# A change to a kernel

A Trainium2 kernel in raw Bass. Each change is traced through the code before it is run; then its result is given, and at the end why.

## The inputs

From the reference program:

~~~python
D_MODEL = 1024
BATCH = 1
SEQ = 256
DEPTH = 2
DEC_BATCH = 8
DEC_SEQ = 1
PAST_LEN = 1024
PAGE_SIZE = 128
BRANCH_W = D_MODEL // 2
HEAD_DIM = 64
ROPE_THETA = 500000.0
EPS = 1e-6
NEG = -1e30
FORCE = 1e9
Q_BLOCK = 128
HG_HEADS = 4
HG_K = BRANCH_W // HG_HEADS
HG_V = BRANCH_W // HG_HEADS
HG_CHUNK = 64
DSA_HEADS = BRANCH_W // HEAD_DIM
DSA_KV_HEADS = 2
IDX_HEADS = 8
IDX_DIM = 64
DSA_TOPK = 256
NSA_HEADS = BRANCH_W // HEAD_DIM
NSA_KV_HEADS = 2
CMP_BLOCK = 32
CMP_STRIDE = 16
CMP_HIDDEN = HEAD_DIM
SEL_BLOCK = 64
SEL_TOPN = 16
WINDOW = 512
DSA_KV_W = DSA_KV_HEADS * HEAD_DIM
NSA_KV_W = NSA_KV_HEADS * HEAD_DIM
IN_SPLITS = (
    HG_HEADS * HG_K, HG_HEADS * HG_K, HG_HEADS * HG_V, BRANCH_W,
    DSA_HEADS * HEAD_DIM, DSA_KV_W, DSA_KV_W, IDX_HEADS * IDX_DIM, IDX_DIM, IDX_HEADS, BRANCH_W,
    NSA_HEADS * HEAD_DIM, NSA_KV_W, NSA_KV_W, NSA_KV_W, NSA_KV_W, NSA_KV_W, NSA_KV_W, NSA_HEADS * 3, BRANCH_W,
    D_MODEL, D_MODEL, D_MODEL,
)
def setup_inputs(seed: int = 0) -> dict:
    key = jax.random.key(seed)
    ks = jax.random.split(key, 20)
    nrm = lambda k, shape, scale: scale * jax.random.normal(k, shape, jnp.float32)
    n_pages = PAST_LEN // PAGE_SIZE
    n_used = DEC_BATCH * n_pages
    n_phys = n_used + (n_used + 3) // 4
    page_table = jax.random.permutation(ks[2], n_phys)[:n_used].reshape(DEC_BATCH, n_pages).astype(jnp.int32)
    wc = min(WINDOW, PAST_LEN)
    return {
        'x_prompt': nrm(ks[0], (BATCH, SEQ, D_MODEL), 1.0),
        'x_sample': nrm(ks[1], (DEC_BATCH, DEC_SEQ, D_MODEL), 1.0),
        'cache_kv': nrm(ks[3], (DEPTH, n_phys, PAGE_SIZE, CACHE_W), 1.0),
        'page_table': page_table,
        'state_win': nrm(ks[4], (DEPTH, DEC_BATCH, wc, WIN_W), 1.0),
        'state_hgrn': nrm(ks[5], (DEPTH, DEC_BATCH, HG_HEADS, HG_K, HG_V), 0.3),
        'norm_g': 1.0 + nrm(ks[6], (DEPTH, D_MODEL), 0.02),
        'w_in': nrm(ks[7], (DEPTH, D_MODEL, IN_COLS), D_MODEL ** -0.5),
        'hgrn_lb_logits': nrm(ks[8], (DEPTH, HG_HEADS * HG_K), 0.5),
        'hgrn_onorm_g': 1.0 + nrm(ks[9], (DEPTH, HG_HEADS * HG_V), 0.02),
        'dsa_qk_norm_g': 1.0 + nrm(ks[10], (DEPTH, 2, HEAD_DIM), 0.02),
        'dsa_idx_k_norm_g': 1.0 + nrm(ks[11], (DEPTH, IDX_DIM), 0.02),
        'nsa_qk_norm_g': 1.0 + nrm(ks[12], (DEPTH, 4, HEAD_DIM), 0.02),
        'nsa_cmp_pe': nrm(ks[13], (DEPTH, 2, CMP_BLOCK, HEAD_DIM), 0.1),
        'nsa_cmp_w1': nrm(ks[14], (DEPTH, 2, CMP_BLOCK * HEAD_DIM, CMP_HIDDEN), (CMP_BLOCK * HEAD_DIM) ** -0.5),
        'nsa_cmp_b1': nrm(ks[15], (DEPTH, 2, CMP_HIDDEN), 0.01),
        'nsa_cmp_w2': nrm(ks[16], (DEPTH, 2, CMP_HIDDEN, HEAD_DIM), CMP_HIDDEN ** -0.5),
        'w_branch': nrm(ks[17], (DEPTH, 3, BRANCH_W, D_MODEL), BRANCH_W ** -0.5),
        'w_out': nrm(ks[18], (DEPTH, D_MODEL, D_MODEL), D_MODEL ** -0.5),
    }
def setup_inputs(seed=0):
    import zlib
    import numpy as np
    out = dict(_drawn_inputs(seed))
    spreads = {}
    factors = {'hgrn_onorm_g': 5.776,
     'dsa_qk_norm_g': 7.088,
     'dsa_idx_k_norm_g': 6.094,
     'nsa_qk_norm_g': 4.405,
     'nsa_cmp_pe': 5.228,
     'nsa_cmp_b1': 43.758}
    for name, (base, spread) in spreads.items():
        noise = np.random.default_rng([zlib.crc32(name.encode()), seed]).standard_normal(out[name].shape)
        drawn = base * np.exp(spread * noise) if base else spread * noise
        out[name] = jnp.asarray(drawn.astype(out[name].dtype))
    for name, factor in factors.items():
        out[name] = (out[name] * factor).astype(out[name].dtype)
    return out
~~~

## The kernel

This version passes the check below. Parts that the changes do not touch are left out, as marked.

~~~python
import numpy as np
import concourse.bass as bass
from concourse import mybir
from contextlib import ExitStack
F32 = mybir.dt.float32
I32 = mybir.dt.int32
ALU = mybir.AluOpType
ACT = mybir.ActivationFunctionType
AXX = mybir.AxisListType.X
D = 1024
LP = 256
NS = 8
LT = LP + NS
# ... lines 14 to 19 left out
NH = 8
KD = D // 128
# ... lines 22 to 32 left out
ROWS = NS * NH
# ... lines 34 to 38 left out
NPAIR = NS // 2
# ... lines 40 to 49 left out
SLABS = [
# ... lines 51 to 61 left out
    ("hq1", [(C_HQ + 256, 256)], [("T", Z_HQ + 2, 0, 128), ("T", Z_HQ + 3, 128, 128)]),
# ... lines 63 to 75 left out
BACK = ["hf0", "hf1", "hq0", "hq1", "hi0", "hi1"]
GATES = ["g00", "g01", "g10", "g11", "g20", "g21"]
GATE_JOBS = [(n, j) for n in GATES for j in range(2)]
GATE_SLABS = [(f"m{_a}{i}", "mix", _a, i) for _a in range(3) for i in range(4)]
GATE_SLABS += [(f"b{_a}{i}", "branch", _a, i) for _a in range(3) for i in range(2)]
NMIX = 3 * KD
# ... lines 82 to 105 left out
for _n, _kind, _a, _i in GATE_SLABS + OUT_SLABS:
    LAST_USE[_n] = {"mix": f"m {8 * _a + 2 * _i + 1}", "branch": f"b {_a} {4 * _i + 3}",
# ... lines 108 to 121 left out
def constants():
# ... lines 123 to 151 left out
    c["seq_rows"][:] = p[:, None] % 32 == np.arange(ROWS)[None, :] // NH
    c["own_32"][:] = p[:, None] % 32 == np.arange(NS)[None, :]
    c["own_s"][:] = p[:, None] % ROWS // NH == np.arange(NS)[None, :]
# ... lines 155 to 233 left out
def branch_gate_rows():
    m = np.zeros((4, 32, 3, 4, 128), np.float32)
    for h in range(NH):
# ... lines 237 to 239 left out
def hybrid_step(nc, x_cols, pages_kv, page_table, state_win, win_k, win_v, state_hgrn, weights, small_w, cmp_w1,
                const, gate_rows, y_cols, z_keys, z_vals, p_hgrn, s_win, s_hgrn):
    ctx = ExitStack()
    with ctx:
# ... lines 244 to 249 left out
        xT = sb("xT", [128, KD, LT])
# ... lines 251 to 255 left out
        QC = sb("QC", [128, 2, NS * (ROWS + NH)])
# ... lines 257 to 277 left out
        spare = sb("spare", [128, 1])
        epsb = sb("epsb", [128, 1])
# ... lines 280 to 307 left out
        iwD = at(19528, NS, NH)[0:NS]
        iwP = at(19592, 2, NH)
# ... lines 310 to 313 left out
        S = at(14112, NS, 4, 128)
# ... lines 315 to 324 left out
        SC = at(25888, 2, NH, NCP)
# ... lines 326 to 331 left out
        PTC = at(20480, NH, LP)
# ... lines 333 to 350 left out
        PTcx = w1_flat[0:NCS, 0:NS * (ROWS + NH)]
# ... lines 352 to 355 left out
        in_w1 = w1_flat[:, NS * (ROWS + NH):NS * (ROWS + NH) + 5 * LT]
# ... lines 357 to 361 left out
        mT = at(6336, KD, LT)
# ... lines 363 to 374 left out
        ps = ctx.enter_context(nc.psum_tensor("ps", [128, 8, 512], F32))
# ... lines 376 to 386 left out
            def mark(self, step):
                assert self.steps[self.done % len(self.steps)] == step, (step, self.steps, self.done)
                self.done += 1
                return 1
# ... lines 391 to 403 left out
        nx_v = Steps("nx_v", [f"x {k}" for k in range(KD)])
# ... lines 405 to 416 left out
        pidx_p = Steps("pidx_p", ["iw"] + [f"dot {h}" for h in range(NH)])
        pidx_a = Steps("pidx_a", ["iw"] + [f"relu {h}" for h in range(NH)])
        pidx_v = Steps("pidx_v", [f"acc {h}" for h in range(NH)] + ["mask"])
        sidx_v = Steps("sidx_v", ["qf", "iwd", "iws", "new", "flat", "left out"])
# ... lines 421 to 429 left out
        mx_p = Steps("mx_p", [f"m {n}" for n in range(NMIX)])
        mx_a = Steps("mx_a", [f"m {n}" for n in range(NMIX)])
# ... lines 432 to 446 left out
        dc_a = Steps("dc_a", ["hb 0"] + sum([[f"hid {p}", f"c {p}", f"hb {p + 1}"] for p in range(NPAIR - 2)], [])
                     + ["hid 2", "c 2", "scores", "hb 3", "hid 3", "c 3", "e cmp", "t cmp", "e w", "e", "PT"])
        dx_p = Steps("dx_p", [f"x {k}" for k in range(2)])
        ga_p = Steps("ga_p", [f"b {a} {d}" for a in range(3) for d in range(KD)] + [f"o {i}" for i in range(KD)])
        ga_a = Steps("ga_a", [f"sg {a}" for a in range(3)])
        ga_v = Steps("ga_v", [f"b {a} {d}" for a in range(3) for d in range(KD)])
# ... lines 453 to 477 left out
        def queries_of(a, s):
            o = s * (ROWS + NH) - s % NPAIR * NH
            return QC[:, a, o:o + 32]
        def page_numbers(engine, odd, seqs=range(NS)):
# ... lines 482 to 492 left out
        def load_keys(engine, l, u, odd, pages, sequences=(0, 1)):
# ... lines 494 to 512 left out
        def _(sp):
            def x_columns(i):
                sp.dma_start(xT[:, 2 * i:2 * i + 2, :], x_cols[:, 2 * i:2 * i + 2, :]).then_inc(x_in[i], 16)
            x_columns(0)
            for l in range(DEPTH):
                l1 = bass.ds(l, 1)
                def send(name):
                    slot = SLOT_AT[name][0]
                    at_ = STREAM.index(name)
                    if l and at_ < NSLOT:
                        sp.wait_ge(ga_p.sem, ga_p(l - 1, LAST_USE[LAST_IN_SLOT[slot]]))
                    if at_ >= NSLOT:
# ... lines 525 to 529 left out
                        else:
                            sp.wait_ge(ga_p.sem, ga_p(l, LAST_USE[old]))
# ... lines 532 to 617 left out
            for i in range(KD):
                sp.wait_ge(nx_v.sem, nx_v(DEPTH - 1, f"x {i}"))
                sp.dma_start(y_cols[:, i, :], xT[:, i, :]).then_inc(y_out, 16)
# ... lines 621 to 692 left out
        def _(pe):
# ... lines 694 to 704 left out
            for l in range(DEPTH):
                def project(name, only=None):
# ... lines 707 to 711 left out
                    for j, job in enumerate(jobs):
# ... lines 713 to 717 left out
                        if n < 4:
                            if l:
                                pe.wait_ge(nx_v.sem, nx_v(l - 1, f"x {4 + n}"))
# ... lines 721 to 764 left out
                for name in FRONT:
                    if name in SLAB_OF:
                        project(name)
                    else:
                        group(name)
                project("hf0")
                group("ss nq")
                project("hf1")
                project("hq0", 0)
                pe.wait_ge(grp_v.sem, grp_v(l, "zr nq"))
                for t in range(3):
                    n = 128 if t < 2 else NS
                    cols = slice(t * 128, t * 128 + n)
                    for i, z in enumerate((Z_DV, Z_NSV, Z_NWV)):
                        last = nc.tensor.transpose(ps[0:n, 2 + t, 128 * i:128 * i + 128], Z[:, z, cols], ident)
                last.then_inc(rows_p.sem, rows_p.mark("rows"))
                project("hq0", 1)
                pe.wait_ge(rows_a.sem, rows_a(l, "rows"))
                for t in range(2):
                    last = nc.tensor.transpose(ps[:, 2, t * NH:t * NH + NH], Z[0:NH, Z_IW, t * 128:t * 128 + 128], ident[0:NH, 0:NH])
                last.then_inc(pidx_p.sem, pidx_p.mark("iw"))
                def dots(n):
                    if n >= 2:
                        pe.wait_ge(pidx_a.sem, pidx_a(l, f"relu {n - 2}"))
                    h = HEADS[n]
                    r, j, bank = halves[h // 4], h % 4, 4 + n % 2
                    mm(ps[:, bank, 0:128], Z[r, Z_IQ + j, 0:128], Z[r, Z_IK, 0:128], start=True, stop=True)
                    mm(ps[:, bank, 128:384], Z[r, Z_IQ + j, 128:256], Z[r, Z_IK, 0:256], start=True, stop=True)\
                        .then_inc(pidx_p.sem, pidx_p.mark(f"dot {n}"))
                def key_scores(pair):
                    for i in range(2):
                        pe.wait_ge(ik_in[pair][i], (l + 1) * NPG * 16)
                    for i, h2 in enumerate(halves):
                        last = mm(ps[h2, 6, :], QI[:, pair * ROWS:(pair + 1) * ROWS], ikT[:, pair, i * 512:i * 512 + 512],
                                  start=(pair == 0), stop=(pair == 3))
                    last.then_inc(skey_p.sem, skey_p.mark(f"dot {pair}"))
                dots(0)
                dots(1)
                pe.wait_ge(sidx_v.sem, sidx_v(l, "iwd"))
                iwd = iwD.rearrange("p s h -> p (s h)")
                mm(ps[0:NS, 3, 0:64], ones[0:NS, 0:NS], iwd, start=True, stop=True)
                mm(ps[0:NS, 3, 64:128], Z[0:HD, Z_IK, seq_cols], QF[0:HD, 0, :], start=True, stop=True)
                for h2 in halves:
                    last = mm(ps[h2, 6, 0:NS], iwd, ones[0:NS, 0:NS], start=True, stop=True)
# ... lines 809 to 824 stand in the diff
                key_scores(2)
                project("hi1", 0)
                key_scores(3)
                project("hi1", 1)
                gates = iter(GATE_JOBS)
                mixes = iter(range(NMIX))
                def arrived(name):
                    slot, use, dmas = SLOT_AT[name]
                    pe.wait_ge(slab_in[slot], (l * SLOT_DMAS[slot] + dmas) * 16)
                    return slab_view(name)
                def mix(bank, after=None):
                    n = next(mixes)
                    if after is not None:
                        pe.wait_ge(mx_a.sem, mx_a(l, f"m {after}"))
                    a, d = n // KD, n % KD
                    v = arrived(f"m{a}{d // 2}")
                    for k in range(KD):
                        last = mm(ps[:, bank, 0:LT], v[:, k, (d % 2) * 128:(d % 2) * 128 + 128], hT[:, k, :], start=(k == 0), stop=(k == KD - 1))
                    last.then_inc(mx_p.sem, mx_p.mark(f"m {n}"))
                def mixed(n):
                    pe.wait_ge(mx_a.sem, mx_a(l, f"m {n}"))
                Zq = Z[:, Z_HQ:Z_HQ + 4, :]
                pe.wait_ge(hg_v.sem, hg_v(l, "f"))
                for t in range(2):
                    for h in range(4):
                        last = mm(ps[:, 2 + t, h * 128:h * 128 + 128], kT[:, h, t * 128:t * 128 + 128], Zq[:, h, t * 128:t * 128 + 128], start=True, stop=True)
                last.then_inc(hg_p.sem, hg_p.mark("a diag"))
                pe.wait_ge(sidx_a.sem, sidx_a(l, "relu"))
                for q in range(4):
                    h2 = halves[q // 2]
                    last = mm(ps[eight[q], 7, 0:NQ], iwS[h2], RI[h2, (q % 2) * NQ:(q % 2) * NQ + NQ], start=True, stop=True)
                last.then_inc(sidx_p.sem, sidx_p.mark("flat"))
                for i in range(8):
# ... lines 858 to 871 left out
                    project(*next(gates))
                project(*next(gates))
                pe.wait_ge(hg_v.sem, hg_v(l, "a 6"))
                pe.wait_ge(sidx_v.sem, sidx_v(l, "flat"))
# ... lines 876 to 883 left out
                project(*next(gates))
# ... lines 885 to 893 left out
                project(*next(gates))
# ... lines 895 to 904 left out
                project(*next(gates))
# ... lines 906 to 922 left out
                mix(0)
# ... lines 924 to 940 left out
                mixed(0)
# ... lines 942 to 944 left out
                mix(6)
                mix(7)
                mix(6, after=1)
                for a in range(3):
                    for t in range(2):
                        for g in range(2):
                            pe.wait_ge(at_v.sem, at_v(l, f"n {a}{t}{g}"))
                            if a and t == 0:
                                mixed(3 + 2 * a)
# ... lines 954 to 958 left out
                    for t in range(2):
# ... lines 960 to 964 left out
                        else:
                            mixed(3)
# ... lines 967 to 970 left out
                    if a < 2:
                        pe.wait_ge(at_v.sem, at_v(l, f"ev {a}0"))
                        mix(6)
                        pe.wait_ge(at_v.sem, at_v(l, f"s {a + 1}01"))
                        mix(0)
# ... lines 976 to 981 left out
                mix(2)
# ... lines 983 to 986 left out
                mix(3)
# ... lines 988 to 993 left out
                mix(2, after=8)
                mix(3, after=9)
                mix(2, after=10)
                mixed(12)
                pe.wait_ge(cp_v.sem, cp_v(l, "n"))
                for t in range(2):
                    for h in range(NH):
                        last = nc.tensor.transpose(ps[0:NCP, h // 2, (h % 2) * 256 + t * 128:(h % 2) * 256 + t * 128 + 128], SC[:, t, h, :], ident)
                last.then_inc(cp_p.sem, cp_p.mark("t"))
                mix(7)
                pe.wait_ge(cp_a.sem, cp_a(l, "t"))
                for t in range(2):
                    for g, r in enumerate(halves):
                        if g and t:
                            mixed(13)
# ... lines 1009 to 1012 left out
                for c in range(3):
# ... lines 1014 to 1022 left out
                    if c < 2:
                        mix(6 + c)
                    else:
                        mix(6, after=14)
# ... lines 1027 to 1037 left out
                               start=(p == 0), stop=(p == NPAIR - 1))
                def compress(u):
                    p, hf = u // 2, u % 2
                    if hf == 0 and p >= 2:
                        pe.wait_ge(dc_a.sem, dc_a(l, f"c {p - 2}"))
                    blocks = KB[u % 4].rearrange("p e i c -> p (e i) c")
                    out = ps[:, 6 + p % 2, :].rearrange("p (e v x) -> p v e x", e=2, v=2)
                    for kv in range(2):
                        for t in range(ST):
                            o = K_CMP + (kv * ST + t) * 2 * NPB8
                            last = mm(out[:, kv, :, 64 * hf:64 * hf + 64], w1[:, kv, t, :], blocks[:, :, o:o + 2 * NPB8],
                                      start=(t == 0), stop=(t == ST - 1))
                    last.then_inc(pg_p.sem, pg_p.mark(f"u {u}"))
                def compressed(p):
                    pe.wait_ge(dc_a.sem, dc_a(l, f"hid {p}"))
                    b = 6 + p % 2
                    mm(ps[:, b, 0:2 * NCS], w2[:, 0, :], hid[:, 0, :, :], start=True, stop=True)
                    for e in range(2):
                        last = mm(ps[0:NCS, b, 128 + 128 * e:256 + 128 * e], hid[:, 1, e, :], w2[:, 1, :], start=True, stop=True)
                    last.then_inc(dc_p.sem, dc_p.mark(f"w {p}"))
                for u in range(NUNIT):
                    for i in range(2):
                        pe.wait_ge(page_in[u % 4][i], (l * 2 + u // 4 + 1) * 64)
                    if u == 0:
                        pe.wait_ge(cp_v.sem, cp_v(l, "gb 2"))
                        mixed(16)
                    page_scores(u)
                    if u % 2:
                        window_scores(u // 2)
                    compress(u)
                    if u >= 2 and u % 2 == 0:
                        compressed(u // 2 - 1)
                for a, (h, c) in enumerate(((halves[0], 0), (halves[1], 0), (halves[0], NS))):
# ... lines 1071 to 1082 stand in the diff
                    last = mm(ps[0:ROWS, 3, 0:NCS], QC[:, 1, b * ROWS:(b + 1) * ROWS], ckd[:, b, :], start=(b == 0), stop=(b == NS - 1))
                last.then_inc(dc_p.sem, dc_p.mark("s cmp"))
                mix(6, after=17)
                pe.wait_ge(dc_v.sem, dc_v(l, "n cmp"))
                nc.tensor.transpose(ps[0:NCS, 4, 0:ROWS], sc4[0:ROWS, 0:NCS], ident[0:ROWS, 0:ROWS]).then_inc(dc_p.sem, dc_p.mark("t cmp"))
                pe.wait_ge(dc_a.sem, dc_a(l, "t cmp"))
                mm(ps[halves[1], 3, 0:NSEL], PTc[0:NCS, :], K("cover", NCS), start=True, stop=True).then_inc(dc_p.sem, dc_p.mark("imp"))
                pe.wait_ge(dc_v.sem, dc_v(l, "ptx cmp"))
                for b in range(NS):
                    mm(ps[0:ROWS, 7, 0:128], PTcx[:, b * ROWS:(b + 1) * ROWS], CV[0:NCS, b, :], start=(b == 0), stop=(b == NS - 1))
                pe.wait_ge(dc_v.sem, dc_v(l, "imp"))
                mm(ps[halves[1], 3, 0:NSEL], K("group_sum")[halves[1], :], dr[halves[1], 0:NSEL], start=True, stop=True)\
                    .then_inc(dc_p.sem, dc_p.mark("group imp"))
                mix(6, after=18)
                mix(5)
                mixed(19)
                pe.wait_ge(dc_v.sem, dc_v(l, "new p"))
                for i in range(8):
                    nc.tensor.transpose(ps[:, 2 + 4 * (i // 4), (i % 4) * 128:(i % 4) * 128 + 128], SS[:, i * 128:i * 128 + 128], ident)
                for i in range(4):
                    nc.tensor.transpose(ps[:, 4, i * ROWS:(i + 1) * ROWS], SW[0:ROWS, i * 128:i * 128 + 128], ident[0:ROWS, 0:ROWS])
                nc.tensor.transpose(ps[0:NS, 4, 256:384], dr[:, 24:24 + NS], ident)
                nc.tensor.transpose(ps[0:NS, 4, 384:448], dr[0:ROWS, 32:32 + NS], ident[0:ROWS, 0:ROWS]).then_inc(dc_p.sem, dc_p.mark("PT"))
                mix(3)
                pe.wait_ge(dc_a.sem, dc_a(l, "PT"))
                for b in range(NS):
                    for a in range(3):
                        mm(ps[eight[b % 4], 4 * (b // 4) + a, 0:128], pn8[:, a * ROWS + b * NH:a * ROWS + (b + 1) * NH], vn[:, a, :],
                           start=True, stop=False)
                pe.wait_ge(v_in[0], (l + 1) * NS * 4 * 16)
                pe.wait_ge(v_in[1], (l + 1) * NS * 5 * 16)
                for k in range(2):
                    for i in range(NPG):
                        for a in range(2):
                            for q in range(4):
                                b = 4 * k + q
                                mm(ps[eight[q], 4 * k + a, 0:128], PTd[:, 2 * i + a, b * NH:(b + 1) * NH], V[:, b, i, a, :],
                                   start=False, stop=i == NPG - 1)
                    for i in range(4):
                        for q in range(4):
                            b = 4 * k + q
                            last = mm(ps[eight[q], 4 * k + 2, 0:128], PTd[:, 2 * NPG + i, b * NH:(b + 1) * NH], Vw[:, b, i, :], start=False, stop=i == 3)
                    last.then_inc(dx_p.sem, dx_p.mark(f"x {k}"))
                mix(3, after=21)
                pe.wait_ge(dc_v.sem, dc_v(l, "scaled"))
                for k in range(2):
                    for a in range(3):
                        nc.tensor.transpose(ps[:, 6 + k, a * 128:a * 128 + 96 + NH], so[all4, k, a * 128:a * 128 + 128], ident[all4, all4])
                last = nc.tensor.transpose(ps[:, 6, 384:384 + ROWS], soc, ident[0:ROWS, 0:ROWS])
                last.then_inc(dc_p.sem, dc_p.mark("oT"))
                mix(5)
                for a in range(3):
                    if a == 1:
                        pe.wait_ge(dc_v.sem, dc_v(l, "ev"))
                    for i in range(2):
                        v = arrived(f"b{a}{i}")
                        for dd in range(4):
                            d = 4 * i + dd
                            if a == 0 and d == 3:
                                mixed(22)
                            if a or d >= 4:
                                pe.wait_ge(ga_v.sem, ga_v(l, f"b {a} {d - 4}" if d >= 4 else f"b {a - 1} {d + 4}"))
# ... lines 1145 to 1157 stand in the diff
        taken = float(np.float32(TAKEN))
        @block.scalar
        def _(act):
            A = nc.scalar.activation
            def copy(out, in_, scale=1.0):
                return A(out, in_, ACT.Copy, scale=scale)
            def silu_gates(a):
                y = Y[:, a].rearrange("p a j t -> p (a j t)")
                A(y, y, ACT.Silu)
            act.sem_inc(proj_free, 2)
            small_loads(nc.scalar, 0)
            act.wait_ge(init_done, 2)
            for l in range(DEPTH):
                A(spare[:, :], epsb[:, :], ACT.Ln)
                for k in range(KD):
                    if l == 0:
                        act.wait_ge(x_in[k // 2], 16)
                    else:
                        act.wait_ge(nx_v.sem, nx_v(l - 1, f"x {k}"))
                    A(SQX[:, k, :], xT[:, k, :], ACT.Square).then_inc(norm_a.sem, norm_a.mark(f"sq {k}"))
                act.wait_ge(norm_p.sem, norm_p(l, "sum"))
                A(rstd, ps[:, 7, 0:LT], ACT.Ln, scale=1.0 / D, bias=epsb[:, :])
                act.drain()
                A(rstd, rstd, ACT.Exp, scale=-0.5).then_inc(norm_a.sem, norm_a.mark("rstd"))
                act.sem_inc(proj_free, 4)
                if l == 0:
                    act.wait_ge(lb_v, 1)
                    A(lbl[:, 0:DEPTH, :], lbl[:, 0:DEPTH, :], ACT.Exp).then_inc(lb_a, 1)
                def evacuate(name, only=None):
                    for j, job in enumerate(SLAB_OF[name][2]):
                        if only not in (None, j):
                            continue
                        n = JOB_AT[name, j]
                        act.wait_ge(proj_ready, l * NJOB + (n + 1))
                        src = ps[0:min(job[3], 128), n % 2, 0:LT]
                        if job[0] == "F":
                            A(fT[:, job[1], :], src, ACT.Sigmoid)
                            A(kT[:, job[1], :], src, ACT.Sigmoid, scale=-1.0).then_inc(proj_free, 1)
# ... lines 1196 to 1201 left out
                        if name == "ikw":
                            b, i, _ = SQUARES[Z_IK]
                            for h in halves:
                                copy(Z[h, Z_IK, :], ps[0:HD, n % 2, 0:LT])
                                A(SQ[b][h, i, :], ps[0:HD, n % 2, 0:LT], ACT.Square)
# ... lines 1207 to 1211 left out
                        if job[1] in SQUARES and job[0] == "T":
                            b, i, group = SQUARES[job[1]]
                            copy(Z[:, job[1], :], src)
                            A(SQ[b][:, i, :], src, ACT.Square).then_inc(proj_free, 1)
# ... lines 1216 to 1218 left out
                        if job[0] == "T":
                            A(Z[0:job[3], job[1], :], src, ACT.Silu if name[:2] == "hq" else ACT.Copy).then_inc(proj_free, 1)
# ... lines 1221 to 1223 left out
                def roots(name):
                    n = GROUPS[name][1]
                    act.wait_ge(grp_p.sem, grp_p(l, f"ss {name}"))
                    act.wait_ge(grp_v.sem, grp_v(l, f"zr {BEFORE[name]}"))
                    A(T1[:, 0:n, :], ps[:, 2:2 + n, 0:LT], ACT.Ln, bias=epsb[:, :])
                    act.drain()
                    A(T1[:, 0:n, :], T1[:, 0:n, :], ACT.Exp, scale=-0.5).then_inc(grp_a.sem, grp_a.mark(f"rs {name}"))
                for name in FRONT[2:]:
                    if name in SLAB_OF:
                        evacuate(name)
                    elif name[:2] == "ss":
                        roots(name[3:])
                evacuate("hf0")
                roots("nq")
                evacuate("hf1")
                evacuate("hq0", 0)
                act.wait_ge(rows_p.sem, rows_p(l, "rows"))
                for t in range(3):
                    n = 128 if t < 2 else NS
                    copy(vrow[0:n, t, :], ps[0:n, 2 + t, 0:384])
                act.drain().then_inc(rows_a.sem, rows_a.mark("rows"))
                evacuate("hq0", 1)
                act.wait_ge(pidx_p.sem, pidx_p(l, "iw"))
                copy(iwP, ps[:, 2, 0:2 * NH].rearrange("p (t h) -> p t h", t=2), IW_SCALE).then_inc(pidx_a.sem, pidx_a.mark("iw"))
                act.wait_ge(sidx_p.sem, sidx_p(l, "iwb"))
                copy(iwB[0:NS, :], ps[0:NS, 3, 0:64], IW_SCALE)
                A(i2, ps[0:NS, 3, 64:128], ACT.Relu)
                act.drain().then_inc(sidx_a.sem, sidx_a.mark("new"))
                def relus(n):
                    act.wait_ge(pidx_p.sem, pidx_p(l, f"dot {n}"))
                    if n >= 2:
                        act.wait_ge(pidx_v.sem, pidx_v(l, f"acc {n - 2}"))
# ... lines 1256 to 1267 stand in the diff
                evacuate("hi0")
                DE = (E_, D_)
                act.wait_ge(hg_v.sem, hg_v(l, "d 0"))
                A(E_, E_, ACT.Exp).then_inc(hg_a.sem, hg_a.mark("e 0"))
                evacuate("hi1", 0)
                act.wait_ge(skey_p.sem, skey_p(l, "dot 3"))
                A(RI, ps[:, 6, :], ACT.Relu).then_inc(sidx_a.sem, sidx_a.mark("relu"))
                evacuate("hi1", 1)
                gates = iter(GATE_JOBS)
                mixes = iter(range(NMIX))
                def take(bank, func=ACT.Copy):
                    n = next(mixes)
                    act.wait_ge(mx_p.sem, mx_p(l, f"m {n}"))
                    if n == 0:
                        act.wait_ge(rows_out, l * 32 + 32)
                    A(mix_at[n], ps[:, bank, 0:LT], func).then_inc(mx_a.sem, mx_a.mark(f"m {n}"))
                for i in range(1, 9):
                    act.wait_ge(hg_v.sem, hg_v(l, f"d {i}"))
                    A(DE[i % 2], DE[i % 2], ACT.Exp).then_inc(hg_a.sem, hg_a.mark(f"e {i}"))
                    evacuate(*next(gates))
                act.wait_ge(hg_p.sem, hg_p(l, "a 7"))
                copy(AT[:, 2, :, :], ps[:, 6, :].rearrange("p (h t) -> p h t", h=4)).then_inc(hg_a.sem, hg_a.mark("far"))
                evacuate(*next(gates))
                act.wait_ge(hg_p.sem, hg_p(l, "o"))
                for t in range(2):
                    last = copy(HO[:, :, t * 128:t * 128 + 128], ps[:, 6 + t, :].rearrange("p (h t) -> p h t", h=4))
                last.then_inc(hg_a.sem, hg_a.mark("o"))
                evacuate(*next(gates))
                act.wait_ge(hg_p.sem, hg_p(l, "kfT"))
                copy(M_[:, 1, :].rearrange("p (b c) -> p b c", b=2), ps[:, 2:4, :]).then_inc(hg_a.sem, hg_a.mark("kfT"))
                act.wait_ge(hg_p.sem, hg_p(l, "kd"))
                copy(HK[all4], ps[all4, 5, 0:128]).then_inc(hg_a.sem, hg_a.mark("kd"))
                evacuate(*next(gates))
                act.wait_ge(hg_p.sem, hg_p(l, "sfin"))
                copy(cb[:, :, 0:128], ps[:, 4, :].rearrange("p (h v) -> p h v", h=4)).then_inc(hg_a.sem, hg_a.mark("sfin"))
                evacuate(*next(gates))
                act.drain()
                silu_gates(slice(0, 2))
                act.wait_ge(hg_p.sem, hg_p(l, "od"))
                copy(od[all4], ps[all4, 5, 128:256]).then_inc(hg_a.sem, hg_a.mark("od"))
                act.wait_ge(hg_p.sem, hg_p(l, "odT"))
# ... lines 1309 to 1314 stand in the diff
                A(hsq[:, 0:2, :], ps[:, 4:6, 0:352], ACT.Ln, scale=1.0 / 128, bias=epsb[:, :])
                A(hsq[:, 2, :], ps[:, 1, 0:352], ACT.Ln, scale=1.0 / 128, bias=epsb[:, :]).then_inc(hg_a.sem, hg_a.mark("ln ss"))
                act.drain()
                A(HSQ, HSQ, ACT.Exp, scale=-0.5).then_inc(hg_a.sem, hg_a.mark("rs"))
                def exps(a):
                    for t, g in GH:
                        act.wait_ge(at_v.sem, at_v(l, f"s {a}{t}{g}"))
                        x = SX[t][:, g, :].rearrange("p (j s) -> p j s", j=4)
                        c = 8 * t + 4 * g
                        for j in range(4):
                            A(x[:, j, :], x[:, j, :], ACT.Exp, scale=-1.0, bias=st[:, c + j:c + j + 1], accum_out=sa[:, c + j:c + j + 1])
                        act.drain().then_inc(at_a.sem, at_a.mark(f"e {a}{t}{g}"))
                        if a == 0 and (t, g) != (0, 0):
                            take((6, 7, 6)[2 * t + g - 1])
                        if a and t:
                            take((6, 0)[g])
                exps(0)
                for a in range(3):
                    for t, g in GH:
                        act.wait_ge(at_p.sem, at_p(l, f"t {a}{t}{g}"))
                        if a:
                            act.wait_ge(at_p.sem, at_p(l, f"o {a - 1}{t}"))
                        elif t:
                            act.wait_ge(hs_out, l * 16 + 16)
                        else:
                            act.wait_ge(hg_out, l * 16 + 16)
                        b, n = ((g, 1), (2 + 2 * g, 2))[t]
                        copy(PT[t][:, g, :].rearrange("p (b c) -> p b c", b=n), ps[:, b:b + n, :]).then_inc(at_a.sem, at_a.mark(f"pt {a}{t}{g}"))
                    if a < 2:
                        exps(a + 1)
                act.wait_ge(cp_p.sem, cp_p(l, "h"))
                copy(hB[0:HD], ps[HD:128, 0:2, 1:18])
                copy(hB[HD:128], ps[0:HD, 0:2, 18:35]).then_inc(cp_a.sem, cp_a.mark("hb"))
                silu_gates(slice(2, 3))
                act.wait_ge(cp_v.sem, cp_v(l, "sum"))
                for kv in range(2):
                    last = A(hidP[:, kv, 0:NCP], hS[:, kv, 0:NCP], ACT.Silu, bias=hbias[:, kv:kv + 1])
# ... lines 1352 to 1359 left out
                A(SC, SC, ACT.Exp).then_inc(cp_a.sem, cp_a.mark("e"))
                for q in range(4):
                    last = A(nbs[32 * q:32 * q + 24, :], Z[32:56, Z_IW, :], ACT.Exp, scale=-1.0)
# ... lines 1363 to 1376 left out
                def shift(p):
# ... lines 1378 to 1380 left out
                    copy(hb[hi], pair_blocks(p, lo)[:, :, 0:NCS, 1]).then_inc(dc_a.sem, dc_a.mark(f"hb {p}"))
                def hidden(p):
                    act.wait_ge(dc_v.sem, dc_v(l, f"sum {p}"))
                    x = hs.rearrange("p (e v) n -> p v e n", e=2)
                    for kv in range(2):
                        last = A(hid[:, kv], x[:, kv], ACT.Silu, bias=hbias[:, kv:kv + 1])
                    last.then_inc(dc_a.sem, dc_a.mark(f"hid {p}"))
                def take_compressed(p):
                    act.wait_ge(dc_p.sem, dc_p(l, f"w {p}"))
                    copy(ckd.rearrange("p (e q) n -> p q e n", e=2)[:, p], ps[:, 6 + p % 2, 0:2 * NCS].rearrange("p (e n) -> p e n", e=2))
                    copy(CV[0:NCS].rearrange("p (e q) n -> p q e n", e=2)[:, p], ps[0:NCS, 6 + p % 2, 128:384].rearrange("p (e n) -> p e n", e=2))\
                        .then_inc(dc_a.sem, dc_a.mark(f"c {p}"))
# ... lines 1393 to 1401 left out
                act.drain().then_inc(dc_a.sem, dc_a.mark("scores"))
# ... lines 1403 to 1407 left out
                A(sc4[0:ROWS, 0:NCS], sc4[0:ROWS, 0:NCS], ACT.Exp, bias=st[0:ROWS, 40:41], accum_out=sa[0:ROWS, 40:41])
                act.drain().then_inc(dc_a.sem, dc_a.mark("e cmp"))
                take(6)
                act.wait_ge(dc_p.sem, dc_p(l, "t cmp"))
                copy(PTc[0:NCS, :], ps[0:NCS, 4, 0:ROWS]).then_inc(dc_a.sem, dc_a.mark("t cmp"))
                take(6)
                act.wait_ge(dc_v.sem, dc_v(l, "masked"))
                A(SW[0:ROWS, 0:WIN + 1], SW[0:ROWS, 0:WIN + 1], ACT.Exp, bias=st[0:ROWS, 44:45], accum_out=sa[0:ROWS, 44:45])
                act.drain().then_inc(dc_a.sem, dc_a.mark("e w"))
                A(SS[:, 0:PAST + 1], SS[:, 0:PAST + 1], ACT.Exp, bias=st[:, 43:44], accum_out=sa[:, 43:44])
                act.drain().then_inc(dc_a.sem, dc_a.mark("e"))
# ... lines 1419 to 1424 left out
                act.drain().then_inc(dc_a.sem, dc_a.mark("PT"))
                take(3)
                act.drain()
                for a in range(3):
                    if a == 0:
                        act.wait_ge(back_in, l * 16 + 16)
                    for x in sig[a]:
                        last = A(x, x, ACT.Sigmoid)
# ... lines 1433 to 1436 left out
        def _(ve):
            TT, TS, STT, TC = nc.vector.tensor_tensor, nc.vector.tensor_scalar, nc.vector.scalar_tensor_tensor, nc.vector.tensor_copy
            RED = nc.vector.tensor_reduce
            def rest():
                ve.memset(spare[:, :], 0.0)
            ve.memset(idle, 0.0)
            ve.drain().then_inc(idle_set, 1)
            ve.memset(epsb[:, :], EPS)
# ... lines 1445 to 1452 left out
            def weighted(l, k):
                TS(XG[:, k, :], xT[:, k, :], gx[:, k:k + 1], None, ALU.mult).then_inc(xg_v.sem, xg_v.mark(f"g {k}"))
# ... lines 1455 to 1480 left out
            for l in range(DEPTH):
# ... lines 1482 to 1488 left out
                for k in range(KD):
                    STT(hT[:, k, :], xT[:, k, :], gx[:, k:k + 1], rstd, ALU.mult, ALU.mult).then_inc(norm_v.sem, norm_v.mark(f"hT {k}"))
# ... lines 1491 to 1523 left out
                for a in range(2):
                    TC(QC[:, a, :].rearrange("p (b x) -> p b x", b=NS)[:, :, 0:NH], qf[:, 1 + a, :, :])
                ve.drain().then_inc(sidx_v.sem, sidx_v.mark("qf"))
                i8 = ident[0:NS, 0:NH]
                TT(iwD, Z[0:NH, Z_IW, seq_cols].unsqueeze(2).to_broadcast([NH, NS, NH]), i8.unsqueeze(1).to_broadcast([NH, NS, NH]), ALU.mult)\
                    .then_inc(sidx_v.sem, sidx_v.mark("iwd"))
# ... lines 1530 to 1532 left out
                for u, h2 in enumerate(halves):
                    for g, h in enumerate(halves):
                        TC(qi[h2, :, u * NH + 4 * g:u * NH + 4 * g + 4], Z[h, Z_IQ:Z_IQ + 4, LP + u:LT:2].rearrange("p j a -> p a j"))
                ve.wait_ge(sidx_p.sem, sidx_p(l, "iwb"))
                STT(iwS, ps[:, 6, 0:NS], IW_SCALE, K("own_s"), ALU.mult, ALU.mult)
                ve.drain().then_inc(sidx_v.sem, sidx_v.mark("iws"))
# ... lines 1539 to 1556 left out
                ve.drain().then_inc(sidx_v.sem, sidx_v.mark("new"))
# ... lines 1558 to 1673 left out
                def dropped_ties(step):
# ... lines 1675 to 1679 left out
                    if step == 2:
                        TT(dropped[all4], dropped[all4], equal[all4], ALU.add)
                        ve.drain().then_inc(sidx_v.sem, sidx_v.mark("left out"))
                decays(0)
                for i in range(9):
# ... lines 1685 to 1696 left out
                    if i == 0:
# ... lines 1698 to 1700 left out
                        ve.drain().then_inc(sidx_v.sem, sidx_v.mark("flat"))
# ... lines 1702 to 1793 left out
                TT(SC, SC, K("cmp_mul").rearrange("p (t c) -> p t c", t=2).unsqueeze(2).to_broadcast([128, 2, NH, NCP]), ALU.mult)\
# ... lines 1795 to 1816 left out
                def join(p):
                    ve.wait_ge(dc_a.sem, dc_a(l, f"hb {p}"))
# ... lines 1819 to 1839 left out
                ve.wait_ge(dc_a.sem, dc_a(l, "scores"))
# ... lines 1841 to 1864 left out
                ve.wait_ge(dc_a.sem, dc_a(l, "e cmp"))
# ... lines 1866 to 1868 left out
                ve.wait_ge(dc_a.sem, dc_a(l, "t cmp"))
                TC(PTcx.rearrange("p (b x) -> p b x", b=NS)[:, :, 0:NH], PTc[0:NCS].rearrange("p (b h) -> p b h", b=NS))\
# ... lines 1871 to 1893 left out
                ve.wait_ge(dc_a.sem, dc_a(l, "e w"))
# ... lines 1895 to 1897 left out
                ve.wait_ge(dc_a.sem, dc_a(l, "e"))
# ... lines 1899 to 1907 left out
                TC(so[all4, 0, :].rearrange("p (a c) -> p a c", a=3), ps[all4, 0:3, 0:128])
                ve.wait_ge(dx_p.sem, dx_p(l, "x 1"))
                TC(so[all4, 1, :].rearrange("p (a c) -> p a c", a=3), ps[all4, 4:7, 0:128])
                ve.drain().then_inc(dc_v.sem, dc_v.mark("scaled"))
                ve.wait_ge(dc_p.sem, dc_p(l, "oT"))
                by_pair = lambda x: x.rearrange("p j (k b) -> p j k b", k=2)
                for gg, r in enumerate(halves):
                    o = ps[r, 6:8, 0:384].rearrange("p k (a b x) -> p a k b x", a=3, b=4)[:, :, :, :, 4 * gg:4 * gg + 4].rearrange("p a k b j -> p a j k b")
                    oc = ps[r, 6, 384:384 + ROWS].rearrange("p (s g j) -> p g j s", g=2, j=4)[:, gg]
                    TT(by_pair(Y[r, 1, :, seq_cols]), by_pair(Y[r, 1, :, seq_cols]), o[:, 0], ALU.mult)
                    TT(o3[r, 0], gbs[r, 0:4, :], oc, ALU.mult)
                    for c in (1, 2):
                        TT(by_pair(o3[r, c]), by_pair(gbs[r, 4 * c:4 * c + 4, :]), o[:, c], ALU.mult)
                ve.drain()
                TT(o3[:, 0], o3[:, 0], o3[:, 1], ALU.add)
                ve.drain()
                TT(o3[:, 3], o3[:, 0], o3[:, 2], ALU.add)
                ve.drain()
                TT(Y[:, 2, :, seq_cols], Y[:, 2, :, seq_cols], o3[:, 3], ALU.mult)
                ve.drain().then_inc(dc_v.sem, dc_v.mark("ev"))
                for a in range(3):
                    ve.wait_ge(ga_a.sem, ga_a(l, f"sg {a}"))
                    for d in range(KD):
                        if a == 2 and d >= 6:
                            ve.wait_ge(mx_a.sem, mx_a(l, f"m {16 + d}"))
                        ve.wait_ge(ga_p.sem, ga_p(l, f"b {a} {d}"))
                        gate = sig_at[8 * a + d]
                        if a == 0:
                            TT(mT[:, d, :], ps[:, d % 4, 0:LT], gate, ALU.mult)
                        else:
                            TT(mtmp[:, d % 2, :], ps[:, d % 4, 0:LT], gate, ALU.mult)
                            ve.drain()
                            TT(mT[:, d, :], mT[:, d, :], mtmp[:, d % 2, :], ALU.add)
# ... lines 1941 to 1947 stand in the diff
                        ve.drain()
                        for k in range(3) if d == 2 else [d]:
                            weighted(l + 1, k)
                        square_added(l + 1, d - 1)
                if l + 1 < DEPTH:
                    square_added(l + 1, KD - 1)
                TT(lb[:, :], lb[:, :], lbl[:, bass.ds(l + 1, 1), :].rearrange("p a h -> p (a h)"), ALU.add)
                ve.drain()
                TS(lb1[:, :], lb[:, :], -1.0, 1.0, ALU.mult, ALU.add)
                ve.drain().then_inc(x_ready, 1)
        for steps in all_steps:
            assert steps.done and steps.done % steps.n == 0, (steps.steps[0], steps.done, steps.n)
_OUTS = [(128, KD, LT), (DEPTH, 128, 6, LT), (DEPTH, 128, 3, LT), (DEPTH, 128, 4, 128), (DEPTH, NS, WIN - 1, 256),
         (DEPTH, 128, NS, 4, 128)]
def kernel(**inputs):
    import numpy as _np
    import concourse.bacc as _bacc
    from concourse import mybir as _mybir
    from concourse.bass_utils import run_bass_kernel_spmd as _run
    nc = _bacc.Bacc("TRN2", target_bir_lowering=False, num_devices=1)
    a = {name: _np.asarray(value) for name, value in inputs.items()}
    given = {"x_cols": tokens_last(a["x_prompt"], a["x_sample"])}
    cache = a["cache_kv"]
    given["pages_kv"] = page_blocks(cache)
    given["page_table"], given["state_win"] = a["page_table"], a["state_win"]
    given["win_k"], given["win_v"] = window_layouts(a["state_win"])
    given["state_hgrn"] = a["state_hgrn"].transpose(0, 3, 1, 2, 4)
    given["weights"] = weight_stream(a["w_in"], a["w_branch"], a["w_out"])
    given["small_w"] = small_weights(a["norm_g"], a["hgrn_lb_logits"], a["hgrn_onorm_g"], a["dsa_qk_norm_g"], a["dsa_idx_k_norm_g"],
                                     a["nsa_qk_norm_g"], a["nsa_cmp_pe"], a["nsa_cmp_b1"], a["nsa_cmp_w2"])
    given["cmp_w1"] = first_weights(a["nsa_cmp_w1"]).reshape(DEPTH, 128, 2 * ST * 128)
    given["const"] = constants()
# ... lines 1980 to 1997 left out
~~~

## The check

Each version is built for the chip and then run in the instruction-level simulator with its race detector on. The run must end, and the outputs must be finite and agree with the reference within bounds. A version can fail by a data race, a semaphore race, a deadlock, NaN or inf, wrong values, a read of memory that it has not written, or a refusal by the build. The simulator fills memory that was never written with NaN and refuses most reads of bytes that still belong to an earlier tile.

## Change 1, to the kernel above

~~~diff
--- before.py
+++ after.py
@@ -809,16 +809,16 @@
                 last.then_inc(sidx_p.sem, sidx_p.mark("iwb"))
                 pe.wait_ge(pidx_a.sem, pidx_a(l, "iw"))
                 pe.wait_ge(sidx_a.sem, sidx_a(l, "new"))
+                project("hq1", 0)
                 dots(2)
                 dots(3)
-                project("hq1", 0)
+                pe.wait_ge(sidx_v.sem, sidx_v(l, "iws"))
+                key_scores(0)
                 dots(4)
                 dots(5)
-                pe.wait_ge(sidx_v.sem, sidx_v(l, "iws"))
-                key_scores(0)
+                project("hq1", 1)
                 dots(6)
                 dots(7)
-                project("hq1", 1)
                 pe.wait_ge(pidx_a.sem, pidx_a(l, f"relu {NH - 1}"))
                 key_scores(1)
                 project("hi0")
@@ -1071,12 +1071,12 @@
                     mm(ps[h, 5, c:c + NS], QF[:, 1 + min(a, 1), :], kn[:, a, :], start=True, stop=True)
                 pe.wait_ge(sidx_v.sem, sidx_v(l, "left out"))
                 mm(ps[0:ROWS, 5, 32:33], K("seq_rows")[eight[3]], dropped[eight[3], NQ:NQ + 1], start=True, stop=True)
+                pe.wait_ge(dc_a.sem, dc_a(l, "c 2"))
+                mix(6)
                 pe.wait_ge(dc_a.sem, dc_a(l, "scores"))
                 for q in range(4):
                     last = mm(ps[0:ROWS, (0, 1, 2, 4)[q], 0:NQ], K("seq_rows")[eight[q]], dropped[eight[q], 0:NQ], start=True, stop=True)
                 last.then_inc(dc_p.sem, dc_p.mark("new"))
-                pe.wait_ge(dc_a.sem, dc_a(l, "c 2"))
-                mix(6)
                 compressed(NPAIR - 1)
                 pe.wait_ge(dc_a.sem, dc_a(l, f"c {NPAIR - 1}"))
                 for b in range(NS):
@@ -1145,13 +1145,17 @@
                             for j in range(4):
                                 last = mm(ps[:, d % 4, 0:LT], v[:, j, dd * 128:dd * 128 + 128], Y[:, a, j, :], start=(j == 0), stop=(j == 3))
                             last.then_inc(ga_p.sem, ga_p.mark(f"b {a} {d}"))
-                pe.wait_ge(ga_v.sem, ga_v(l, "b 2 7"))
-                for d in range(KD):
+                views = [arrived("o0"), arrived("o1")]
+                for k in range(KD):
+                    pe.wait_ge(ga_v.sem, ga_v(l, f"b 2 {k}"))
+                    for d in range(4):
+                        last = mm(ps[:, 4 + d, 0:LT], views[d // 2][:, k, (d % 2) * 128:(d % 2) * 128 + 128], mT[:, k, :], start=(k == 0), stop=(k == KD - 1))
+                        if k == KD - 1:
+                            last.then_inc(ga_p.sem, ga_p.mark(f"o {d}"))
+                for d in range(4, KD):
                     v = arrived(f"o{d // 2}")
-                    if d >= 4:
-                        pe.wait_ge(nx_v.sem, nx_v(l, f"x {d - 4}"))
                     for k in range(KD):
-                        last = mm(ps[:, d % 4, 0:LT], v[:, k, (d % 2) * 128:(d % 2) * 128 + 128], mT[:, k, :], start=(k == 0), stop=(k == KD - 1))
+                        last = mm(ps[:, d - 4, 0:LT], v[:, k, (d % 2) * 128:(d % 2) * 128 + 128], mT[:, k, :], start=(k == 0), stop=(k == KD - 1))
                     last.then_inc(ga_p.sem, ga_p.mark(f"o {d}"))
         LARGEST = float(np.finfo(np.float32).max)
         IW_SCALE = NH ** -0.5 * HD ** -0.5
@@ -1256,12 +1260,12 @@
                     A(RL[:, n % 2, :], ps[:, 4 + n % 2, 0:384], ACT.Relu).then_inc(pidx_a.sem, pidx_a.mark(f"relu {n}"))
                 relus(0)
                 relus(1)
-                relus(2)
-                relus(3)
                 evacuate("hq1", 0)
-                for n in range(4, NH):
+                for n in range(2, 6):
                     relus(n)
                 evacuate("hq1", 1)
+                relus(6)
+                relus(7)
                 act.drain().then_inc(hg_a.sem, hg_a.mark("gates"))
                 act.wait_ge(hg_v.sem, hg_v(l, "f"))
                 A(D_, fT[:, :, 0:LP], ACT.Ln).then_inc(hg_a.sem, hg_a.mark("ln"))
@@ -1309,6 +1313,7 @@
                 copy(HO[:, :, seq_cols], ps[:, 4, 0:128].rearrange("p (h s) -> p h s", h=4)[:, :, 0:NS]).then_inc(hg_a.sem, hg_a.mark("odT"))
                 act.drain()
                 A(HSQ, HO.rearrange("p h t -> p (h t)"), ACT.Square).then_inc(hg_a.sem, hg_a.mark("sq"))
+                A(spare[:, :], epsb[:, :], ACT.Ln)
                 take(0)
                 act.wait_ge(hg_p.sem, hg_p(l, "ss"))
                 hsq = HSQ.rearrange("p (i c) -> p i c", i=3)
@@ -1941,7 +1946,7 @@
                         ve.drain().then_inc(ga_v.sem, ga_v.mark(f"b {a} {d}"))
                 for d in range(KD):
                     ve.wait_ge(ga_p.sem, ga_p(l, f"o {d}"))
-                    TT(xT[:, d, :], xT[:, d, :], ps[:, d % 4, 0:LT], ALU.add).then_inc(nx_v.sem, nx_v.mark(f"x {d}"))
+                    TT(xT[:, d, :], xT[:, d, :], ps[:, (d + 4) % 8, 0:LT], ALU.add).then_inc(nx_v.sem, nx_v.mark(f"x {d}"))
                     if l + 1 < DEPTH and d >= 2:
                         if d == 2:
                             ve.wait_ge(small_in, (l + 2) * 16)
~~~

### Trace

1. Diff, hunk by hunk.
 - PE, indexer part: `project("hq1", 0)` moves ahead of `dots(2)`, `key_scores(0)` ahead of `dots(4)`, and `project("hq1", 1)` ahead of `dots(6)`. This touches banks 0/1 (projections), 4/5 (dots) and 6 (keys), with `pidx_*`, `sidx_v`, `skey_p`, `proj_*`.
 - PE, decode part: `mix(6)` and its `c 2` wait move ahead of the `scores` wait (bank 6, `mx_p`).
 - PE, output projection: outputs 0..3 run k-outer into banks 4..7, waiting `b 2 k` per k. Outputs 4..7 go into banks 0..3 without an `nx_v` wait.
 - ACT: relus and `hq1` evacuations are reordered to match.
 - ACT: one more `A(spare[:, :], epsb[:, :], ACT.Ln)`.
 - DVE: the residual add reads bank `(d + 4) % 8`.

2. Can the first reorder lock PE and ACT together? ACT now runs relu 0, relu 1, hq1 0, relu 2..5, hq1 1, relu 6, 7. PE runs dots 0, 1, hq1 0, dots 2, 3, keys 0, dots 4, 5, hq1 1, dots 6, 7.
 - First trip: `dots(2)` waits `relu 0`, which needs only dot 0.
 - ACT's evacuation of hq1 0 needs a projection that PE issues before dot 2.
 - Middle: dot 4 waits `relu 2`, which needs dot 2 (already issued) and `acc 0`.
 - Last: hq1 1 follows dots 4 and 5, and ACT evacuates it after relu 5. Dot 6 waits relu 4, which precedes it on ACT.
 - No cycle appears. The marks of `pidx_p` and `pidx_a` keep their order, and so does the sequence of projection jobs.

3. Is `key_scores(0)` early with respect to bank 6? DVE reads it in `STT(iwS, ps[:, 6, 0:NS], ...)`, then drains and marks `iws`. PE still waits `sidx_v(l, "iws")` before `key_scores(0)`. The `qi` copies precede that drain, so QI is written as well. DVE reaches `iws` after `iwb`, which PE marked before `dots(2)`. The three lines left out just ahead of the `qi` copies are not visible. `key_scores(1)` keeps its `relu 7` wait and follows on the same queue.

4. Does the earlier Silu write of hq1 disturb a reader? It writes `Z[:, Z_HQ + 2]` and then `Z_HQ + 3`, while dots read `Z_IQ + j` and `Z_IK`. The index constants are left out. `Z_HQ` and `Z_HQ + 1` are already written around the dots by hq0, which suggests separate columns but does not prove it. The `gates` drain still follows both evacuations.

5. The moved `mix(6)` is n = 17 (`mixed(16)` before the page loop, `after=17` later). Bank 6 last held pair 2. `compressed(2)` at u = 6 writes it and ACT's `c 2` reads it. DVE's sum 2 precedes `hid 2`, hence `c 2`. PE waits `c 2` before mixing. The last pair uses bank 7. ACT's sequence c 2, scores, ..., `take(6)` needs nothing from this mix until that take. Slab m20 was already awaited for n = 16. The move closes.

6. Output projection, arithmetic. For k = 0 the four matmuls start banks 4, 5, 6, 7; k = 3 accumulates; k = 7 stops, and marks o 0, o 1, o 2, o 3 in order. Each open group has its own bank, so one start cannot clear another group's bits. Outputs 4..7 start banks 0..3 and mark o 4..o 7. DVE reads d = 0 from bank 4, d = 3 from bank 7, d = 4 from bank 0, d = 7 from bank 3. Writer and reader agree. `mT[:, k, :]` is drained before `b 2 k`, so the moving operand is ready.

7. Banks 0..3 for outputs 4..7: their last readers are DVE's `b 2 4`..`b 2 7`. PE has waited `b 2 7` at k = 7, so the removed `nx_v` wait is not missed. In the next layer, job n < 4 waits `x {4 + n}`. For n = 0 that is x 4, which reads bank 0. DVE's queue is FIFO, so x 0..x 3, which read banks 4..7, are done by then. Bank 7's norm sum would be exposed only if issued before that wait; those lines are left out.

8. Could `arrived("o1")`, now demanded up front, lock against the weight stream? Slab o1 would have to reuse o0's slot. `slab_in` holds several slots (`NSLOT`), and earlier uses end by the branch matmuls that PE has already issued. No lock shows.

9. Who last reads banks 4..7 before the new writes at k = 0?
 - Bank 4: DVE's `so` copy, ordered by `scaled`.
 - Banks 6 and 7: the `oT` reads, ordered by `ev`, which PE awaits at a = 1.
 - Bank 5: the `mix(5)` after `oT`. The mix before it, `mix(3, after=21)`, is m 22, as `mixed(22)` for bank 3 at branch 0 d = 3 confirms. So bank 5 holds m 23.

10. Which edge puts ACT's take of m 23 before PE's new write of bank 5 (d = 1, k = 0)? PE has no `mixed(23)`. It waits `ga_v(l, "b 2 0")`. DVE waits m 23 only in `if a == 2 and d >= 6: ve.wait_ge(mx_a.sem, mx_a(l, f"m {16 + d}"))`, that is d = 6 for m 22 and d = 7 for m 23. So only `b 2 7` carries the edge. The old code waited `b 2 7` and used banks 0..3 besides. The new code writes bank 5 with `start=True` after `b 2 0`, seven marks too early. `mixed(22)` does not cover m 23.

11. Can `sg 2` carry it instead? DVE waits `sg 2` before `b 2 0`, and ACT is FIFO, so a take of m 23 ahead of the `sg 2` increment would close the gap. That take is in the four lines left out after the sigmoids. DVE's separate waits for m 22 and m 23, although it already holds `sg 2`, indicate that these takes follow it, in which case nothing orders the pair. The Trainium skill's page "PSUM — Partial Sum Buffer" says that a TensorE write and a ScalarE read of one bank and quadrant together raise a collision, and tells authors to guard by bank. Nothing in print supplies that guard.

12. The added Ln writes `spare` in mid-layer on ACT, while DVE's `rest()` memsets the same `spare`. Its calls are not printed. If any lies near this point, the two writes are also unordered. `epsb` was set before `init_done`. The operands are legal, and the earlier Ln at the layer's top has the same form.

13. Weighing. The reorders, the new bank map, the marks and the slab waits hold. The weak place is bank 5: the output matmul for d = 1 starts after `b 2 0`, while the only printed edge from ACT's read of m 23 reaches PE through `b 2 7`. The unseen ACT tail could rescue it, though DVE's own waits speak against that. The `spare` write is a second, lesser risk of the same kind. The forecast is a data race on PSUM bank 5 between ACT's read of the last mix and PE's first output matmuls.

Verdict before the run: it fails with a data race (chance of passing: 27 in 100).

### Result

The version failed with a data race.

~~~text
PsumBankConflict: PSUM bank conflict (core 0): PE WRITE(ps) and the earlier Activation READ(ps) both use PSUM bank 5, partitions 0-31, and nothing orders them: the earlier instruction is Activation instruction #260 and engine PE is only synchronized with Activation instructions through #259.
Prior Instruction I-7209 : ACT Activation wait:S[mx_p]>=24 out=[dt.float32@arena_set+9264:[[30680, 128], [1, 264]]] in=[dt.float32@ps_set+2560:[[4096, 128], [1, 264]], 0, 1, 0] func=ActivationFunctionType.Sigmoid  update:S[mx_a]++1
Current Instruction I-4764 :  PE Matmult out=[dt.float32@ps_set+2560:[[4096, 128], [1, 264]]] in=[dt.float32@arena_set+6336:[[30680, 128], [1, 264]], dt.float32@slab_set+4224:[[6144, 128], [1, 128]]] start_tensor_calc=True stop_tensor_calc=False tile_size=(128, 128) tile_position=(0, 0) 
~~~

## Trying a fix

Steps 9 to 11 found it. The earlier side, Activation #260, waits mx_p>=24 (m 23, layer 0) and reads ps+2560, 5 * 512, bank 5; the PE matmul opens that bank for d = 1, k = 0. A repair must supply mixed(23) before the k loop.

~~~diff
--- before.py
+++ after.py
@@ -1146,4 +1146,5 @@
                                 last = mm(ps[:, d % 4, 0:LT], v[:, j, dd * 128:dd * 128 + 128], Y[:, a, j, :], start=(j == 0), stop=(j == 3))
                             last.then_inc(ga_p.sem, ga_p.mark(f"b {a} {d}"))
+                mixed(23)
                 views = [arrived("o0"), arrived("o1")]
                 for k in range(KD):
~~~

The wait puts ACT's read of bank 5 before every output matmul. It cannot lock: the old code waited `b 2 7`, which already needed m 23. No semaphore count changes. The extra Ln on `spare` ran earlier in layer 0 without a message. The remaining risk is bank 7, now read by x 3, against the next layer's norm sum in left-out lines; that sum likely follows the waits on x 4 and later. A pass is likely. Chance of passing: 85 in 100.

The patched version passed the check.

The run confirms that `mixed(23)` supplies the missing order; the patched version was not run on a chip. The patch cures the fault and keeps the k-outer projection. It gives up a possible overlap of d = 0, k = 0 in bank 4 with ACT's read of bank 5; the wait could stand just before d = 1, so "before the k loop" in the try is stricter than the fault requires. The forecast's reading of the bank 7 norm sum was a guess at left-out lines.

## Why change 1 failed

The deciding rule is one engine at a time in a PSUM bank and quadrant, from the Trainium skill's page "PSUM — Partial Sum Buffer". Before the change, the single wait for `b 2 7` and the use of banks 0 to 3 protected these lines. That page says that the chip raises `PSUM_COLLISION` and that colliding reads mostly return wrong data; a PE write landing first would also lose the last mix. The fault can occur on a chip whenever ACT is late.

The trace in hindsight. The forecast was right, and step 10 decided it. Step 11 leaned on left-out ACT lines; the message settles that no order through `sg 2` covers the read.

Step 12 is right that the printed body of `rest()` memsets `spare`, but its conclusion that a call near this point would leave the two writes unordered is unsupported: nearness alone does not show that an order is missing, no call is printed, and the added Ln stands in the patched version, which passed with no race reported. Step 13's "second, lesser risk" falls with it. The reorders of steps 2 to 5 also stand in the patched version, though no run tested them alone.

To carry over. When a loop that waited once for the last mark is split into per-step waits and moved to other PSUM banks, find the last access to each new bank by another engine, read or write, and check which mark carries its release; here it came only with the final one.
